# A change to a kernel

A Trainium2 kernel in raw Bass. Each change is traced through the code before it is run; then its result is given, and at the end why.

## The inputs

From the reference program:

~~~python
D_MODEL = 1024
BATCH = 1
SEQ = 1024
DEPTH = 1
D_MIX = D_MODEL
D_A = D_MIX // 2
D_B = D_MIX - D_A
CHUNK = 128
H_A = 4
HD_A = D_A // H_A
H_B = 4
HD_B = D_B // H_B
CONV_W = 31
D_FF = 4 * D_MODEL
IN_COLS = 2 * D_A + 2 * D_B
EPS = 1e-6
DEPTH_2 = 2
N_A_LAYERS = DEPTH_2 // 2
N_B_LAYERS = DEPTH_2 - N_A_LAYERS
QB = 128
DA_HEAD_DIM = 64
DA_HEADS = D_MODEL // (2 * DA_HEAD_DIM)
DA_QK = DA_HEADS * 2 * DA_HEAD_DIM
DA_V = DA_HEADS * 2 * DA_HEAD_DIM
DA_IN = 2 * DA_QK + DA_V + DA_V
LAMBDA_INIT = tuple(0.8 - 0.6 * math.exp(-0.3 * l) for l in range(N_A_LAYERS))
SB_HEAD_DIM = 64
SB_HEADS = D_MODEL // SB_HEAD_DIM
SB_W = SB_HEADS * SB_HEAD_DIM
SB_IN = SB_W + SB_W
ROPE_THETA = 500000.0
ROT_DIM = DA_HEAD_DIM // 4
RMS_EPS = 1e-6
_drawn_inputs = setup_inputs
def setup_inputs(seed=0):
    out = dict(first_inputs(seed))
    for name, value in second_inputs(seed + 1).items():
        if name != "x":
            out[name + "_2"] = value
    return out
def setup_inputs(seed=0):
    import zlib
    import numpy as np
    out = dict(_drawn_inputs(seed))
    spreads = {}
    factors = {'sgu_ln_g': 3.856,
     'sgu_ln_b': 8.0,
     'conv_ln_b': 4.939,
     'a_norm_2': 4.021,
     'a_q_norm_2': 8.0,
     'a_k_norm_2': 8.0,
     'a_lq1_2': 7.542,
     'a_lk1_2': 5.4,
     'a_lk2_2': 4.772,
     'a_subln_2': 6.245,
     'kv_norm_2': 7.005,
     'b_norm_2': 7.102}
    for name, (base, spread) in spreads.items():
        noise = np.random.default_rng([zlib.crc32(name.encode()), seed]).standard_normal(out[name].shape)
        drawn = base * np.exp(spread * noise) if base else spread * noise
        out[name] = __import__('jax').numpy.asarray(drawn.astype(out[name].dtype))
    for name, factor in factors.items():
        out[name] = (out[name] * factor).astype(out[name].dtype)
    return out
~~~

## The kernel

This version passes the check below. Parts that the changes do not touch are left out, as marked.

~~~python
import math
from contextlib import ExitStack
import concourse.bass as bass
from concourse import mybir
F32 = mybir.dt.float32
F16 = mybir.dt.float16
BF16 = mybir.dt.bfloat16
I32 = mybir.dt.int32
ALU = mybir.AluOpType
ACT = mybir.ActivationFunctionType
AX = mybir.AxisListType
P = 128
S = 1024
D = 1024
NT = S // P
# ... lines 16 to 31 left out
    def up(self, *key, by=1):
        self.n += by
        self.value[key] = self.n
        return self.sem, by
# ... lines 36 to 40 left out
    def then_inc(self, sem, by):
        return self
class Program:
    def __init__(self, engine=None):
        self.engine, self.passed = engine, {}
    def wait_ge(self, sem, value):
        if sem and self.passed.get(sem.name, 0) < value:
            self.passed[sem.name] = value
            if self.engine:
                self.engine.wait_ge(sem, value)
    def matmul(self, *a, **k):
        return self.engine.matmul(*a, **k) if self.engine else Nothing()
# ... lines 53 to 71 left out
        return self.engine.scalar_tensor_tensor(out=out, in0=in0, scalar=scalar, in1=in1, op0=op0, op1=op1)
# ... lines 73 to 86 left out
class Banks:
    def __init__(self, ps):
        self.aps = [ps[:, 512 * i:512 * i + 512] for i in range(8)]
        self.turn, self.place, self.held, self.before, self.emptied = 0, {}, {}, {}, {}
        self.among = range(8)
    def again(self):
        self.turn, self.held = 0, {}
    def take(self, key):
        i = self.among[self.turn % len(self.among)]
        self.turn += 1
        return self.take_at(key, i)
    def take_at(self, key, i):
        self.place[key], self.before[key] = i, self.held.get(i)
        self.held[i] = key
        return self.aps[i]
# ... lines 102 to 104 left out
        up = signal.up(*mark)
# ... lines 106 to 108 left out
    def free(self, key):
        return self.emptied.get(self.before[key], (None, 0))
# ... lines 111 to 142 left out
def block_kernel(nc, A):
    ctx = ExitStack()
    with ctx:
        def sb(name, shape, dt=F32):
            return ctx.enter_context(nc.sbuf_tensor(name, shape, dt))
# ... lines 148 to 187 left out
        PS = ctx.enter_context(nc.psum_tensor("PS", [P, 4096], F32))
        banks = Banks(PS)
# ... lines 190 to 192 left out
        ssc, minus_ssc, nothing = scl[:, 14:15], scl[:, 15:16], scl[:, 16:17]
# ... lines 194 to 255 left out
        def cols512(n):
            return slice(512 * n, 512 * n + 512)
# ... lines 258 to 286 left out
        FT = R2[:, 0:4096].rearrange("p (k n) -> p k n", k=4)
# ... lines 288 to 313 left out
        QT = R2[:, :].bitcast(F16).rearrange("p (t s k q) -> p t s k q", t=8, s=2, k=8)
        KTt = R3[:, 0:8192].bitcast(F16).rearrange("p (s k n) -> p s k n", s=2, k=8)
        VV = view_kt(R1)
        def qkb(u):
            return (R3[:, 4096:6144] if u < 16 else R1[:, 0:2048])[:, 512 * (u % 4):512 * (u % 4) + 512]
        GG = R0[:, :].rearrange("p (t d) -> p t d", t=8)
        EA = [WS[:, 1024 * i:1024 * i + 1024] for i in range(4)]
        E2 = [WS[:, 4096 + 1024 * i:5120 + 1024 * i] for i in range(3)]
        AT = [OV[:, 0:1024], WS[:, 7168:8192]]
        def ea(u):
            return RG[:, 512 * u:512 * u + 512] if u < 4 else EA[u % 4]
        def e2(u):
            return RG[:, 2048 + 512 * u:2560 + 512 * u] if u < 3 else E2[u % 3]
        X3 = view_kt(R3)
        K2 = R1[:, :].bitcast(F16).rearrange("p (s k n) -> p s k n", s=2, k=8)
        V2 = view_kt(R2)
        Q2 = R3[:, 0:8192].bitcast(F16).rearrange("p (s k n) -> p s k n", s=2, k=8)
        V2_BEFORE = [OV[:, 1024 * i:1024 * i + 1024] for i in range(2)]
        LEFT = [RG[:, 12288 + 1024 * i:13312 + 1024 * i] for i in range(4)] + [RG[:, 4096:5120]]
        TURNED = [OV[:, 0:1024], OV[:, 1024:2048], RG[:, 6144:7168], RG[:, 7168:8192]]
        gate_junk = RG[:, 5120:5632].bitcast(F16)
        later = dg[:, :, :].rearrange("p t q -> p (t q)").bitcast(BF16)
        def left(u):
            return LEFT[u % 5]
        def turned_at(u):
            return TURNED[u % 4]
        GT = [RG[:, 8192:12288], R0[:, 0:4096]]
        GATED = [R0[:, 4096:8192], R0[:, 0:4096]]
        def gate_at(i, g):
            return GT[i // 4].rearrange("p (k t q) -> p k t q", k=8, t=4)[:, 4 * g:4 * g + 4, i % 4, :]
        def gated_at(i, g):
            return GATED[i // 4].rearrange("p (k t q) -> p k t q", k=8, t=4)[:, 4 * g:4 * g + 4, i % 4, :]
        G2 = [("g2", c, mi, n) for n in range(2) for c in range(2) for mi in range(4)]
        HG = R3[:, 0:8192].bitcast(F16).rearrange("p (t g s k q) -> p t g s k q", t=8, g=2, s=2, k=4)
        def g_lhs(k, t, s):
            return HG[:, t, k // 4, s, k % 4, :]
        XB3 = view_kt(R1)
        OUT = [R2[:, 1024 * i:1024 * i + 1024] for i in range(8)]
        turned_taps = 16
        taps_order = ([(0, w) for w in range(1, 11)]
                      + [(m, w) for w in range(1, TAPS - 10) for m, w in ((0, w + 10), (1, w))]
                      + [(m, w) for w in range(1, 11) for m, w in ((1, w + 20), (2, w))]
                      + [(2, w) for w in range(11, TAPS)] + [(3, w) for w in range(turned_taps + 1, TAPS)])
        ao_order = [(c, n, mi) for c in range(2) for n in range(2) for mi in range(4)]
        out_order = [(n, c, mi) for n in range(2) for c in range(2) for mi in range(4)]
        half_first = [(mi, n) for n in range(2) for mi in range(4)]
        tile_first = [(mi, n) for mi in range(4) for n in range(2)]
        q_units = [(c, t) for c in range(2) for t in range(4)] + [(c, t) for c in range(2) for t in range(4, 8)]
        qk_units = [(0, c, t) for c, t in q_units] + [(1, c, t) for c in range(2) for t in range(NT)]
        da_groups = [(i, range(h, h + n)) for i in range(NT) for n in [(4, 2, 1, 1, 1, 1, 1, 1)[i]]
                     for h in range(0, 8, n)]
        da_first = sum(i < 4 for i, _ in da_groups)
        def da_bank(u, c):
            if u < da_first:
                return 2 * (u % 3) + c
            return 2 * ((da_first + 2 * (u - da_first) + c) % 3)
# ... lines 370 to 378 stand in the diff
            return ls[:, 64 * c + 8 * i + h:64 * c + 8 * i + h + n]
        sb_groups = [(i, [*range(h, h + n, 2), *range(h + 1, h + n, 2)]) for i in range(NT)
                     for n in [(8, 4, 2, 2, 1, 1, 1, 1)[i]] for h in range(0, 16, n)]
        sb_last = {i: max(u for u, (j, _) in enumerate(sb_groups) if j == i) for i in range(NT)}
        sb_steps = [[u] for u, (i, _) in enumerate(sb_groups) if i < 4]
        sb_steps += [[u, u + 1] for u in range(len(sb_steps), len(sb_groups), 2)]
        sb_pieces = range(28, 36)
        sb_sums = {max(z for z, us in enumerate(sb_steps) if sb_groups[us[0]][0] == i) + 4: i for i in range(7)}
        def piece(a, z):
            at = 512 * (z - sb_pieces[0])
            return a[:, at:at + 512]
        def sb_pitch(i):
            return (128, 256, 512, 512)[i] if i < 4 else 1024
        def sb_scores(u):
            i, hs = sb_groups[u]
            z = PS[:, 1024 * (u % 2):1024 * (u % 2) + len(hs) * sb_pitch(i)]
            return z.rearrange("p (h k) -> p h k", h=len(hs))[:, :, 0:width(i)]
        def by_head(buffer, u):
            i, hs = sb_groups[u]
            return buffer[:, 0:len(hs) * width(i)].rearrange("p (h k) -> p h k", h=len(hs))
        def halves(n):
            return [(s, 512 * s, min(512, n - 512 * s)) for s in range((n + 511) // 512)]
        def sb_halves(u):
            i, hs = sb_groups[u]
            return halves(len(hs) * width(i))
        def width(i):
            return 128 * (i + 1)
        sb_units = [(u, s) for us in sb_steps for u in us for s, _, _ in sb_halves(u)]
        def down_order(c, n):
            return [("down", c, mi, n) for mi in range(8)]
        ff_middle = {c: down_order(c - 2, 0) + down_order(c - 2, 1) for c in range(2, 8)}
        ff_end = [down_order(6, 0), down_order(7, 0), down_order(6, 1) + down_order(7, 1)]
        def tensor(e):
            full = sig("bank_full")
            def product_t(i, m, n, rhs, key, bank=None, ready=None, between=None):
                b = banks.take(key) if bank is None else banks.take_at(key, bank)
                e.wait_ge(*sig("weight").at(i))
                e.wait_ge(*banks.free(key))
                last = 3 if w_wide(i) else 7
                for k in range(last + 1):
                    if between and k == 4:
                        between()
                    if ready:
                        e.wait_ge(*ready(k))
                    for ws, hs in ((0, 0), (0, 1), (1, 0)):
                        mm = e.matmul(b, w_half(i, ws)[:, k, 128 * m:128 * m + 128], rhs(k, n, hs),
                                      start=(k == 0 and ws + hs == 0), stop=(k == last and ws == 1))
                mm.then_inc(*full.up(*key))
                last_product[i] = key
            def product_n(i, t, key, ready=None, bank=None, lhs=h_lhs):
                b = banks.take(key) if bank is None else banks.take_at(key, bank)
                e.wait_ge(*sig("weight").at(i))
                e.wait_ge(*banks.free(key))
                for k in range(8):
                    if ready:
# ... lines 434 to 439 left out
            def bound(i):
                b = banks.take(("bound", i))
                e.wait_ge(*sig("w_peak").at(i))
                e.wait_ge(*banks.free(("bound", i)))
# ... lines 444 to 451 left out
            def sums(name, n):
                b = banks.take(("sums", name, n))
                e.wait_ge(*sig("square_sum").at(name, n, 7))
                e.wait_ge(*banks.free(("sums", name, n)))
# ... lines 456 to 460 left out
            def spread(*key):
                b = banks.take(("spread",) + key)
                e.wait_ge(*sig("diagonal").at(*key))
                e.wait_ge(*banks.free(("spread",) + key))
                e.matmul(b, ones[:, :], dg[:, :, :].rearrange("p t q -> p (t q)"),
                         start=True, stop=True).then_inc(*full.up("spread", *key))
            def tokens(name, n, X, places, ks=range(8)):
                for k in ks:
                    b = banks.take_at((name, n, k), places[k])
                    e.wait_ge(*banks.free((name, n, k)))
# ... lines 471 to 476 left out
            def tokens_turned():
                e.wait_ge(*sig("diagonal").at("tokens"))
                for k in range(8):
                    b = banks.take_at(("ht", 0, k), k)
                    e.wait_ge(*banks.free(("ht", 0, k)))
# ... lines 482 to 485 left out
            def first_values():
                out = [banks.take_at(("val", m, 0), m) for m in range(2)]
                for q in range(4):
                    e.wait_ge(*sig("w_high").at(0, q))
                    for m in range(2):
                        if q == 0:
                            e.wait_ge(*banks.free(("val", m, 0)))
# ... lines 493 to 510 left out
            e.wait_ge(*banks.free(("cols",)))
# ... lines 512 to 520 left out
            for m in range(4):
# ... lines 522 to 524 left out
                if m == 0:
                    b = banks.take_at(("taps",), 7)
                    e.wait_ge(*sig("small_in").at("all"))
                    e.wait_ge(*banks.free(("taps",)))
# ... lines 529 to 531 left out
            for c in range(3):
                b = banks.take_at(("line", c), (4, 5, 1)[c])
                e.wait_ge(*sig("constants").at("ones"))
                e.wait_ge(*banks.free(("line", c)))
                e.matmul(b, ones[0:1, :], line_t[:, 512 * c:512 * c + 512],
                         start=True, stop=True).then_inc(*full.up("line", c))
            b = banks.take_at(("sgut",), 6)
            e.wait_ge(*sig("constants").at("sgu_w"))
            e.wait_ge(*banks.free(("sgut",)))
# ... lines 541 to 549 left out
            for h in range(4):
                for n in range(2):
                    b = banks.take(("sgu", h, n))
                    e.wait_ge(*sig("constants").at("sgu_b"))
                    e.wait_ge(*banks.free(("sgu", h, n)))
# ... lines 555 to 557 left out
                    for c in range(4):
                        t = 4 * n + c
                        e.wait_ge(*sig("v_norm").at(t))
                        mm = e.matmul(b[:, 128 * c:128 * c + 128], V[:, t, 128 * h:128 * h + 128], sguK[:, h, :],
                                      start=False, stop=True, skip_group_check=True)
                    mm.then_inc(*full.up("sgu", h, n))
            def convolve(ws):
                for w in ws:
                    for n in range(2):
                        key = ("cent", 3, n)
                        if w == 0:
                            banks.take_at(key, 6 + n)
                            e.wait_ge(*banks.free(key))
# ... lines 571 to 574 left out
            def centre(mi):
                for n in range(2):
# ... lines 577 to 579 left out
                    if mi < 3:
                        e.wait_ge(*banks.free(key))
                    e.matmul(b, cent, MIX[:, 4 + mi, cols512(n)],
                             start=(mi < 3), stop=True).then_inc(*full.up("cent", mi, n))
            def centre_sums(mi):
                b = banks.take(("csum", mi))
                e.wait_ge(*banks.free(("csum", mi)))
# ... lines 587 to 593 left out
            def centre_spread(mi):
                for n in range(2):
                    key = ("spread", "mix", n, mi)
                    b = banks.take_at(key, banks.place[("cent", 3, 0)]) if (mi, n) == (3, 1) else banks.take(key)
                    e.wait_ge(*sig("diagonal").at("mix", n, mi))
                    e.wait_ge(*banks.free(("spread", "mix", n, mi)))
                    e.matmul(b, ones[:, :], DGM[n].rearrange("p t q -> p (t q)"),
                             start=True, stop=True).then_inc(*full.up("spread", "mix", n, mi))
            def out_part(part, n, c, mi, ks=range(4), bank=None):
                key = ("out", part, n, c, mi)
                i = 4 + c
                if 0 in ks:
                    b = banks.take(key) if bank is None else banks.take_at(key, bank)
                    e.wait_ge(*sig("weight").at(i))
                    e.wait_ge(*banks.free(key))
                else:
                    b = banks.ap(key)
                for k in ks:
                    if part:
# ... lines 613 to 615 left out
                    for ws, hs in ((0, 0), (0, 1), (1, 0)):
                        mm = e.matmul(b, w_half(i, ws)[:, 4 * part + k, 128 * mi:128 * mi + 128],
                                      MH[part][:, hs, k, cols512(n)],
# ... lines 619 to 657 left out
            def up(c):
                for z, (mi, n) in enumerate(half_first):
                    if c == 0 and z == 2:
                        spread("norm2", 1)
                    product_t(UP[c], mi, n, h_rhs, ("up", c, mi, n), ready=h_ready("norm2", n),
                              between=(lambda: sums("norm2", 1)) if (c, z) == (0, 1) else None)
            def up_seven(c):
                i = UP[c]
                for p in (1, 2, 6, 5, 7, 4, 3):
                    for m in range(2):
                        key = ("up", c, p, m)
                        if p in (1, 2, 5, 4):
                            b = banks.take(key)
                            e.wait_ge(*sig("weight").at(i))
                            e.wait_ge(*banks.free(key))
# ... lines 673 to 680 left out
                        for k in range(4):
                            for ws, hs in ((0, 0), (0, 1), (1, 0)):
                                mm = e.matmul(b, seven_w(p, ws)[:, k, 128 * m:128 * m + 128], seven_h(p, k, hs),
                                              start=(p in (1, 2, 5, 4) and k + ws + hs == 0), stop=(k == 3 and ws == 1),
                                              skip_group_check=p in (6, 7, 3))
# ... lines 686 to 693 left out
            for c in range(2, 8):
                for key in ff_middle[c]:
                    down(key)
                up_seven(c)
            for key in ff_end[0] + ff_end[1]:
                down(key)
            for j, key in enumerate(ff_end[2]):
                if j == 6:
                    sums("final", 0)
                if j == 8:
                    spread("a_norm_2", 0)
                down(key)
            def qk_turn(u):
                b = banks.take(("qt", u))
                e.wait_ge(*sig("rotated").at(u))
                e.wait_ge(*banks.free(("qt", u)))
                for h in range(4):
                    mm = e.transpose(b[:, 128 * h:128 * h + 128], qkb(u)[:, 128 * h:128 * h + 128], ident[:, :])
                mm.then_inc(*full.up("qt", u))
            for u, (which, c, t) in enumerate(qk_units):
                if u == 3:
                    sums("final", 1)
                if u == 4:
                    spread("a_norm_2", 1)
                if u in (7, 10):
                    spread("final_g", u // 10)
                feed(22 + 2 * which + c, t + 1)
                product_n(22 + 2 * which + c, t, ("qk", u), ready=h_ready("a_norm_2", t // 4))
                if u > 2:
                    qk_turn(u - 3)
            for c in range(2):
                for t in range(NT):
                    feed(26 + c, t + 1)
                    product_n(26 + c, t, ("vv", c, t))
                    if c == 0 and t < 3:
                        qk_turn(29 + t)
            for t in range(NT - 1):
                if t == 2:
                    bound(30)
                for c in range(2):
                    product_n(28 + c, t, ("gg", t, c), bank=6 + c if t == NT - 2 else None)
            def finish_turn(i, g, bank=None):
                b = banks.take(("ot", i, g)) if bank is None else banks.take_at(("ot", i, g), bank)
                e.wait_ge(*(sig("o_gated_pool").at(7) if i == 7 else sig("o_gated_dve").at(i, g if i < 4 else 1)))
                e.wait_ge(*banks.free(("ot", i, g)))
                for k in range(4):
                    at = 512 * g + 128 * k
                    mm = e.transpose(b[:, 128 * k:128 * k + 128], GG[:, i, at:at + 128], ident[:, :])
                mm.then_inc(*full.up("ot", i, g))
            e.wait_ge(*sig("constants").at("identity"))
            e.wait_ge(*sig("bank_dve").at("qt", 31))
            def scores(u):
                i, hs = da_groups[u]
                w = width(i)
                def mask(c, x, first):
# ... lines 749 to 772 stand in the diff
                mm.then_inc(*full.up("za", u, 1))
            def turn_a(v, part):
                if 0 <= v < N and part < len(halves(da_width(v))):
                    s, at, n = halves(da_width(v))[part]
                    b = banks.take_at(("ta", v, s), 6)
                    e.wait_ge(*sig("joined_a").at(v))
                    e.wait_ge(*banks.free(("ta", v, s)))
                    for x in range(0, n, 128):
                        mm = e.transpose(b[:, x:x + 128], ea(v)[:, at + x:at + x + 128], ident[:, :])
                    mm.then_inc(*full.up("ta", v, s))
            N = len(da_groups)
            scores(0)
            scores(1)
            product_n(28, NT - 1, ("gg", NT - 1, 0), bank=6)
            scores(2)
            product_n(29, NT - 1, ("gg", NT - 1, 1), bank=7)
            for u in range(2, N + 4):
                if u == 2:
                    scores(3)
                if 4 <= u < N:
                    scores(u)
                turn_a(u - 3, 0)
                if u == N + 3:
                    for i in range(4):
                        finish_turn(i, 0, i)
                if u >= 4:
                    v = u - 4
                    i, hs = da_groups[v]
                    for x, h in enumerate(hs):
                        if h % 4 == 0:
                            banks.take_at(("pva", i, h // 4), 7)
                            e.wait_ge(*banks.free(("pva", i, h // 4)))
                            e.wait_ge(*sig("bank_act").at("vv", 1, NT - 1))
                        bo = banks.ap(("pva", i, h // 4))
                        for j in range(i + 1):
                            at = width(i) * x + 128 * j
                            e.wait_ge(*sig("turned_a").at(v, at // 512))
                            mm = e.matmul(bo[:, 128 * (h % 4):128 * (h % 4) + 128], AT[v % 2][:, at:at + 128],
                                          VV[:, j, 128 * h:128 * h + 128], start=(j == 0), stop=(j == i))
                    mm.then_inc(*full.up("pva", i, hs[-1]))
                turn_a(u - 3, 1)
                if u == N + 3:
                    for i in range(4):
                        finish_turn(i, 1, (i + 4) % 6)
            for z, (c, n, mi) in enumerate(ao_order):
                if z in (2, 3):
                    for i in (2 * z, 2 * z + 1):
                        finish_turn(i, 0)
                        finish_turn(i, 1)
                if z == 13:
                    sums("kv_norm_2", 0)
                if z == 14:
                    spread("kv_norm_2", 0)
                if z == 4:
                    banks.turn = 0
                product_t(30 + c, mi, n, h_rhs, ("ao", c, mi, n), bank=(2, 3, 4, 5)[z] if z < 4 else None,
                          ready=lambda k: sig("bank_dve").at("ot", 4 * n + 3, 1 if n else k // 4))
            for c in range(2):
# ... lines 831 to 849 left out
            def gate_bound(first, last, bank):
                key = ("gate_bound", first)
                b = banks.take_at(key, bank)
                e.wait_ge(*sig("g_peak").at(last - 1))
                e.wait_ge(*banks.free(key))
# ... lines 855 to 857 left out
            def scores(groups):
                items = []
                for u in groups:
                    i, hs = sb_groups[u]
                    for q in range(0, len(hs) * sb_pitch(i), 512):
                        banks.take_at(("zb", u, q), 2 * (u % 2) + q // 512)
                        e.wait_ge(*banks.free(("zb", u, q)))
# ... lines 865 to 867 left out
                for two in range(0, len(items), 2):
                    pair = items[two:two + 2]
                    w = width(pair[0][1])
                    for q in range(0, w, 512):
                        n = min(512, w - q)
                        for a, b in ((0, 0), (0, 1), (1, 0)):
                            for u, i, h, z in pair:
                                pr = slice(64 * (h % 2), 64 * (h % 2) + 64)
                                mm = e.matmul(z[:, q:q + n], Q2[pr, a, h // 2, 128 * i:128 * i + 128],
                                              K2[pr, b, h // 2, q:q + n], start=(a + b == 0), stop=(a == 1))
                                if (a, q + n, two + 2) == (1, w, len(items)) and (len(groups) == 2 or h % 2):
                                    mm.then_inc(*full.up("zb", u))
            def turn(u, s):
                _, at, n = sb_halves(u)[s]
                b = banks.take_at(("tb", u, s), 4 + sb_units.index((u, s)) % 2)
                e.wait_ge(*sig("scanned").at(u))
                e.wait_ge(*banks.free(("tb", u, s)))
# ... lines 885 to 894 left out
            def multiply(work):
                for u, i, x, h, j in work:
                    g = h // 8
                    if h % 8 == 0 and j == 0:
                        banks.take_at(("pvb", i, g), 6 + g)
                        e.wait_ge(*banks.free(("pvb", i, g)))
# ... lines 901 to 925 left out
            def last_halves(t, c):
                e.wait_ge(*sig("weight").at(40 + c))
                for x in range(2):
                    b = banks.take(("fo", t, c, x))
                    e.wait_ge(*banks.free(("fo", t, c, x)))
# ... lines 931 to 935 left out
            for c in range(2):
                for t in range(NT):
# ... lines 938 to 941 left out
                    e.wait_ge(*banks.free(("xr", t, c)))
# ... lines 943 to 951 left out
        def vector(e):
# ... lines 953 to 1327 left out
            def out_scale(part, c):
                if part:
# ... lines 1330 to 1335 left out
            def out_residual(part, n, c, mi):
                key = ("out", part, n, c, mi)
                e.wait_ge(*full.at(*key))
                x = XT[:, 4 * c + mi, cols512(n)]
                e.scalar_tensor_tensor(x, banks.ap(key), col(31 + c) if part else w_scale(4 + c), x, ALU.mult,
# ... lines 1341 to 1390 left out
            def up(c):
                for z in range(8):
                    if c == 0 and z == 1:
                        inverse("norm2", 1)
                        diagonal(("norm2", 0), ("norm2", 1), 4)
                    if c == 0 and z in (2, 3):
                        normalize("norm2", 1, XT, lambda k: SQ2n[:, k, :], range(4 * z - 8, 4 * z - 4))
                    feed(UP[c], z + 1)
                    if c == 0 and z in (5, 6):
                        token_sum({5: 1, 6: 3}[z])
                    if c == 1 and z in (1, 2, 5):
                        sum_low({1: 3, 2: 1, 5: 4}[z])
                    if c == 1 and z in (2, 3):
                        token_sum({2: 2, 3: 4}[z])
                    if z == 0:
                        h_scale(UP[c], "norm2")
                    for y in range(z + 1) if c == 0 and z == 3 else [z] if c or z > 3 else []:
                        ff_square(c, y)
                e.wait_ge(*sig("ff_square").last())
                e.tensor_reduce(col(112 + c % 2), col(96 + 8 * (c % 2), 8), AX.X,
                                ALU.max).then_inc(*sig("ff_peak").up(c))
            def up_sum(c, p, m):
                mi, n = {2: (m, 0), 5: (2 + m, 1), 4: (2 + m, 0), 3: (m, 1)}[p]
                held = FT[:, mi, cols512(n)] if p != 5 else FT[:, mi, cols512(0)]
# ... lines 1415 to 1418 left out
                e.tensor_tensor(FT[:, mi, cols512(n)], banks.ap(key), held, ALU.add).then_inc(*up)
# ... lines 1420 to 1482 left out
                e.tensor_tensor(st[:, 16 + c:20 + c], st[:, 16 + c:20 + c], banks.ap(("sums", "final", n))[:, 4:8],
                                ALU.mult).then_inc(*banks.empty([("sums", "final", n)], sig("bank_dve"), "final", n))
# ... lines 1485 to 1572 left out
            for c in range(2):
                for t in range(NT):
                    feed(26 + c, t + 1)
                    if c == 0 and t < 3:
                        qk_low(29 + t)
                    if t == 0:
                        h_scale(26 + c, "a_norm_2")
            def gate_peak(t):
                e.wait_ge(*sig("gg_gain").at(t))
                e.tensor_reduce(col(32 + t), GG[:, t, :], AX.X, ALU.max, apply_absolute_value=True).then_inc(*step.up())
            for t in range(NT):
                if t == 0:
                    h_scale(28, "a_norm_2")
                    h_scale(29, "a_norm_2")
                    measure(30)
                if t == 2:
                    factor(30)
                if t == 3:
                    convert_low(30)
                if t < NT - 2:
                    gate_peak(t)
            def finish_tile(i):
                r3 = rs[:, 32 + 8 * (i % 4):40 + 8 * (i % 4)].rearrange("p (h o) -> p h o", o=1).broadcast_to([P, 8, P])
                o3 = GG[:, i, :].rearrange("p (h e) -> p h e", h=8)
                e.wait_ge(*sig("o_rs").at(i // 4))
                e.tensor_tensor(o3, o3, r3, ALU.mult).then_inc(*sig("o_gated_dve").up(i, 1))
            def finish_half(i, g):
                r = 32 + 8 * i + 4 * g
                r3 = rs[:, r:r + 4].rearrange("p (h o) -> p h o", o=1).broadcast_to([P, 4, P])
                o3 = GG[:, i, cols512(g)].rearrange("p (h e) -> p h e", h=4)
                e.wait_ge(*sig("o_rs").at(0))
                e.tensor_tensor(o3, o3, r3, ALU.mult).then_inc(*sig("o_gated_dve").up(i, g))
            def finish_mean(bt4):
                l1, m = l_sum(0, 4 * bt4, 0, 32), oss2[:, 32 * bt4:32 * bt4 + 32]
                e.wait_ge(*sig("exp").at(da_first - 1 if bt4 == 0 else len(da_groups) - 1, 1))
                e.tensor_tensor(l1, l1, l1, ALU.mult).then_inc(*step.up())
                e.wait_ge(*step.last())
                e.wait_ge(*sig("o_sum").at(4 * bt4 + 3, 1))
                e.scalar_tensor_tensor(m, l1, EPS * P, m, ALU.mult, ALU.add).then_inc(*sig("o_mean").up(bt4))
            def finish_root(bt4):
                e.wait_ge(*sig("o_root").at(bt4))
                if bt4:
                    e.wait_ge(*sig("o_gated_dve").at(3, 1))
                e.reciprocal(rs[:, 32:64], st[:, 32:64]).then_inc(*sig("o_rs").up(bt4))
            def finish_factor():
                e.wait_ge(*sig("o_top").at())
                e.tensor_scalar(col(124), col(124), math.sqrt(P), None, ALU.mult).then_inc(*step.up())
                e.wait_ge(*step.last())
                power(col(61), col(125), col(124)).then_inc(*sig("o_factor").up())
            def finish_low(i, g):
                key = ("ot", i, g)
                e.wait_ge(*sig("o_high").at(i, g))
                low_half(HT[:, i, g, 0, :, :], HT[:, i, g, 1, :, :],
                         banks.ap(key).rearrange("p (k q) -> p k q", k=4), col(125)).then_inc(
                    *banks.empty([key], sig("bank_dve"), *key))
            def top(u, sides):
# ... lines 1629 to 1635 stand in the diff
                    out = m.rearrange("p (c h) -> p c h", c=2)
                e.wait_ge(*full.at("za", u, sides[-1]))
                if len(sides) == 1:
                    z = da_scores(u, c)
                    if c == 0:
                        e.wait_ge(*full.at("ta", u - 4, halves(da_width(u - 4))[-1][0]))
                    e.wait_ge(*sig("top_a").at(u - 1, 1))
                    spare = ea(u).bitcast(BF16) if c == 0 else scaled_scores
                    e.tensor_tensor_reduce(spare[:, 0:n * w], z, nothing.broadcast_to([P, n * w]), minus_ssc, 3.0e38,
                                           ALU.add, ALU.min, mx[:, m:m + 1]).then_inc(*sig("top_a").up(u, c))
                    return
                e.tensor_reduce(out, z, AX.X, ALU.max, negate=True).then_inc(*sig("top_a").up(u, sides[-1]))
            N = len(da_groups)
            def join_factors(v):
                i, hs = da_groups[v]
                n = 2 if len(hs) == 1 else len(hs)
                at = 8 * (v // 2 % 2 if len(hs) == 1 else v % 2)
                ri, ro = oss[:, at:at + n], oss[:, at + 4:at + 4 + n]
                e.wait_ge(*sig("exp").at(v + 1 if len(hs) == 1 else v, 1))
                e.reciprocal(ri, l_sum(1, i, hs[0], n)).then_inc(*step.up())
                e.wait_ge(*step.last())
                e.scalar_tensor_tensor(ro, l_sum(0, i, hs[0], n), lamt[:, 5:6], ri, ALU.mult,
                                       ALU.mult).then_inc(*step.up())
                e.wait_ge(*step.last())
            def join_sides(v):
                i, hs = da_groups[v]
                w = width(i)
                a, a2 = ea(v), e2(v)
                at = 4 + (8 * (v // 2 % 2) + v % 2 if len(hs) == 1 else 8 * (v % 2))
                for x in range(len(hs)):
                    ax = a[:, w * x:w * x + w]
                    join = e.scalar_tensor_tensor(ax, a2[:, w * x:w * x + w], oss[:, at + x:at + x + 1], ax, ALU.mult,
                                                  ALU.add)
                join.then_inc(*sig("joined_a").up(v))
            for u in range(N + 5):
                if u < da_first:
                    top(u, (0, 1))
                elif u < N:
                    top(u, (0,))
                    top(u, (1,))
                if 2 <= u < N + 2:
                    if len(da_groups[u - 2][1]) > 1 or u % 2 == 0:
                        join_factors(u - 2)
                    join_sides(u - 2)
                if 4 <= u < N + 4 and da_groups[u - 4][1][-1] % 4 == 3:
                    i, hs = da_groups[u - 4]
                    g = hs[-1] // 4
                    gg = GG[:, i, cols512(g)]
                    c0 = 8 * i + 4 * g
                    e.wait_ge(*full.at("pva", i, hs[-1]))
                    e.wait_ge(*sig("gg_gain").at(i))
                    e.wait_ge(*sig("o_square").at(i, g))
                    e.tensor_tensor(gg, banks.ap(("pva", i, g)), gg, ALU.mult).then_inc(
                        *banks.empty([("pva", i, g)], sig("o_out"), i, g))
                    e.tensor_reduce(oss2[:, c0:c0 + 4], sqb.rearrange("p (h e) -> p h e", h=4), AX.X,
                                    ALU.add).then_inc(*sig("o_sum").up(i, g))
# ... lines 1692 to 1865 left out
        def scalar(e):
            full = sig("bank_full")
            def convert(i):
# ... lines 1869 to 1872 left out
                if i == 31:
                    e.wait_ge(*full.at("pva", NT - 1, 7))
                    e.wait_ge(*sig("joined_a").at(len(da_groups) - 1))
# ... lines 1876 to 2100 left out
            def up(c):
                for z in range(8):
                    if c == 0 and z == 1:
                        root("norm2", 1)
                    if c == 0 and z in (2, 3):
                        normalize("norm2", 1, lambda k: SQ2n[:, k, :], range(4 * z - 8, 4 * z - 4))
                    feed(UP[c], z + 1)
                    for y in range(z + 1) if c == 0 and z == 3 else [z] if c or z > 3 else []:
                        ff_relu(c, y)
                    if c == 0 and z == 4:
                        total(7)
                    if c == 1 and z in (0, 1, 4):
                        sum_high({0: 3, 1: 1, 4: 4}[z])
# ... lines 2114 to 2230 left out
                if u == 12:
                    spill()
                qk_square(u)
                if u > 2:
                    qk_high(u - 3)
                which, c, t = qk_units[u]
                feed(22 + 2 * which + c, t + 1)
            for c in range(2):
                for t in range(NT):
                    feed(26 + c, t + 1)
                    if c == 0 and t < 3:
                        qk_high(29 + t)
                    e.wait_ge(*sig("spilled").at())
                    e.wait_ge(*full.at("vv", c, t))
                    e.wait_ge(*sig("w_scale").at(26 + c, 0))
                    e.activation(VV[:, t, cols512(c)], banks.ap(("vv", c, t)), ACT.Copy, scale=w_scale(26 + c)).then_inc(
                        *banks.empty([("vv", c, t)], sig("bank_act"), "vv", c, t))
            def gate_silu(t):
                for c in range(2):
                    key = ("gg", t, c)
                    e.wait_ge(*full.at("gg", t, 1))
                    e.wait_ge(*sig("w_scale").at(28 + c, 0))
                    e.activation(GG[:, t, cols512(c)], banks.ap(key), ACT.Silu, scale=w_scale(28 + c)).then_inc(
                        *banks.empty([key], sig("bank_act"), *key))
            for t in range(NT - 1):
                if t == 3:
                    convert(30)
                gate_silu(t)
            e.activation(lamt[:, 7:8], epst[:, 0:1], ACT.Exp).then_inc(*sig("table").up())
            def finish_high(i, g):
                key = ("ot", i, g)
                e.wait_ge(*sig("o_factor").at())
                e.wait_ge(*full.at("ot", i, g))
                e.activation(HT[:, i, g, 0, :, :], banks.ap(key).rearrange("p (k q) -> p k q", k=4),
                             ACT.Copy, scale=col(125)).then_inc(*sig("o_high").up(i, g))
            def finish_root(bt4):
                e.wait_ge(*sig("o_mean").at(bt4))
                if bt4:
                    e.wait_ge(*sig("o_rs").at(0))
                e.activation(st[:, 32:64], oss2[:, 32 * bt4:32 * bt4 + 32], ACT.Sqrt, scale=1.0 / P).then_inc(*sig("o_root").up(bt4))
            def turned(v, part):
                if 0 <= v < N and part < len(halves(da_width(v))):
                    s, at, n = halves(da_width(v))[part]
                    e.wait_ge(*full.at("ta", v, s))
                    if v >= 2:
                        i, hs = da_groups[v - 2]
                        e.wait_ge(*full.at("pva", i, hs[-1]))
                    e.copy(AT[v % 2][:, at:at + n], banks.ap(("ta", v, s))[:, 0:n]).then_inc(
                        *banks.empty([("ta", v, s)], sig("turned_a"), v, s))
            def exp(u, c):
                i, hs = da_groups[u]
                w = width(i)
                out = ea(u) if c == 0 else e2(u)
                e.wait_ge(*sig("top_a").at(u, c) if u >= da_first else sig("top_a").at(u, 1))
                if c == 0 and u >= 4:
# ... lines 2286 to 2292 stand in the diff
                    e.wait_ge(*sig("constants").at("ssc"))
                    e.activation(m, m, ACT.Copy, scale=ssc).then_inc(*sig("top_scaled").up(u, c))
                    e.wait_ge(*sig("top_scaled").at(u, c))
                for x, h in enumerate(hs):
                    j = da_scale(u, c, x)
                    ex = e.activation(out[:, w * x:w * x + w], da_scores(u, c)[:, w * x:w * x + w], ACT.Exp,
                                      bias=mx[:, j:j + 1], scale=ssc, accum_out=l_sum(c, i, h))
                ex.then_inc(*banks.empty(held, sig("exp"), u, c))
            N = len(da_groups)
            for u in range(N + 5):
                if u == 0:
                    e.wait_ge(*sig("weight").at(30))
                if u < N:
                    exp(u, 0)
                if u == N:
                    finish_root(0)
                turned(u - 3, 1)
                if 4 <= u < N + 4 and da_groups[u - 4][1][-1] % 4 == 3:
                    i, hs = da_groups[u - 4]
                    g = hs[-1] // 4
                    bo = banks.ap(("pva", i, g))
                    e.wait_ge(*full.at("pva", i, hs[-1]))
                    if (i, g) != (0, 0):
                        e.wait_ge(*(sig("o_sum").at(i, 0) if g else sig("o_sum").at(i - 1, 1)))
                    e.activation(sqb, bo, ACT.Square).then_inc(*sig("o_square").up(i, g))
                if u < N:
                    exp(u, 1)
                if da_first <= u < da_first + 8:
                    j = u - da_first
                    e.wait_ge(*sig("raw").at(31))
                    if j:
                        e.wait_ge(*sig("raw_sum").at(j - 1))
                    e.activation(rp_half, w_raw(31)[:, 512 * j:512 * j + 512], ACT.Abs,
                                 accum_out=col(112 + j)).then_inc(*sig("raw_sum").up(j))
                if u == 2:
                    gate_silu(NT - 1)
                    e.wait_ge(*sig("table").at())
                    e.activation(lamt[:, 7:8], epst[:, 0:1], ACT.Exp)
                if u >= 2:
                    turned(u - 2, 0)
                for x in {N + 2: range(4), N + 3: range(4, 8)}.get(u, ()):
                    finish_high(x % 4, x // 4)
            finish_root(1)
            convert(31)
            for z, (c, n, mi) in enumerate(ao_order):
                if z in (2, 3):
                    for i in (2 * z, 2 * z + 1):
                        finish_high(i, 0)
                        finish_high(i, 1)
                if z == 13:
                    root("kv_norm_2", 0)
                square("kv_norm_2", n, 4 * c + mi, X3, sig("bank_dve").at("ao", c, mi, n))
                feed(30 + c, z % 8 + 1)
                if z >= 14:
                    normalize("kv_norm_2", 0, lambda k: SQ2[:, k, :], range(4 * z - 56, 4 * z - 52),
                              full.at("ao", 1, 3, 0))
# ... lines 2349 to 2423 left out
            def one_minus(u):
                i, hs = sb_groups[u]
                g, held = hs[0] // 8, [("zb", u, q) for q in range(0, len(hs) * sb_pitch(i), 512)]
# ... lines 2427 to 2430 left out
                e.activation(by_head(left(u), u), sb_scores(u), ACT.Sigmoid, scale=nsc[:, g:g + 1]).then_inc(
                    *banks.empty(held, sig("one_minus"), u))
# ... lines 2433 to 2506 left out
            def up(c):
                for z in range(8 if c < 2 else 14):
                    feed(UP[c], z + 1)
                e.wait_ge(*sig("ff_peak").at(c))
                across(col(121 + c % 2), col(112 + c % 2)).then_inc(*sig("ff_top").up(c))
# ... lines 2512 to 2576 left out
        def sync(e):
# ... lines 2578 to 2609 left out
            e.wait_ge(*sig("bank_full").at("za", len(da_groups) - 1, 1))
# ... lines 2611 to 2622 left out
            for c in range(2):
                for t in range(NT):
                    for x in range(2) if (t, c) == (NT - 1, 1) else [None]:
                        at = cols512(c) if x is None else slice(512 * c + 256 * x, 512 * c + 256 * x + 256)
# ... lines 2627 to 2632 left out
        def qk_dst(u, s):
            which, c, t = qk_units[u]
            return QT[:, t, s, 4 * c:4 * c + 4, :] if which == 0 else KTt[:, s, 4 * c:4 * c + 4, 128 * t:128 * t + 128]
# ... lines 2636 to 2664 left out
    row, col = i[:, None], i[None, :]
# ... lines 2666 to 2693 left out
~~~

## The check

Each version is built for the chip and then run in the instruction-level simulator with its race detector on. The run must end, and the outputs must be finite and agree with the reference within bounds. A version can fail by a data race, a semaphore race, a deadlock, NaN or inf, wrong values, a read of memory that it has not written, or a refusal by the build. The simulator fills memory that was never written with NaN and refuses most reads of bytes that still belong to an earlier tile.

## Change 1, to the kernel above

~~~diff
--- before.py
+++ after.py
@@ -370,9 +370,16 @@
         def da_width(u):
             i, hs = da_groups[u]
             return len(hs) * 128 * (i + 1)
+        def da_wide(u):
+            return da_groups[u][0] in (4, 5)
+        def da_place(u, c):
+            return 1536 * (u % 2) + c * da_width(u) if da_wide(u) else 512 * da_bank(u, c)
         def da_scores(u, c):
-            b = da_bank(u, c)
-            return PS[:, 512 * b:512 * b + da_width(u)]
+            return PS[:, da_place(u, c):da_place(u, c) + da_width(u)]
+        def da_held(u, c):
+            if da_wide(u):
+                return [3 * (u % 2) + b for b in ((0,), (1, 2))[c]]
+            return [da_bank(u, c) + q // 512 for q in range(0, da_width(u), 512)]
         def da_scale(u, c, x=0):
             return 8 * (u % 4) + c * len(da_groups[u][1]) + x
         def l_sum(c, i, h, n=1):
@@ -749,24 +756,29 @@
                     z = da_scores(u, c)[:, w * x:w * x + w]
                     return e.matmul(z[:, w - 128:w], identb[:, :], maskb[:, :], start=first, stop=not first,
                                     skip_group_check=True)
+                wide = da_wide(u)
                 for c in range(2):
-                    for q in range(0, da_width(u), 512):
-                        banks.take_at(("za", u, c, q), da_bank(u, c) + q // 512)
-                        e.wait_ge(*banks.free(("za", u, c, q)))
-                    if c == 0:
+                    for b in da_held(u, c):
+                        banks.take_at(("za", u, c, b), b)
+                        e.wait_ge(*banks.free(("za", u, c, b)))
+                    if c == wide:
                         mask(0, 0, True)
+                parts = [[(q, min(512, w - q))] * 2 for q in range(0, w, 512)]
+                if wide:
+                    cut = 1024 - w
+                    parts = [[(0, 512), (cut, w - cut)], [(512, w - 512), (0, cut)]]
                 for x, h in enumerate(hs):
                     if x:
                         mask(0, x, True)
                     z = [da_scores(u, c)[:, w * x:w * x + w] for c in range(2)]
-                    for q in range(0, w, 512):
-                        n = min(512, w - q)
+                    for part in parts:
                         for a, b in ((0, 0), (0, 1), (1, 0)):
-                            for c in range(2):
+                            for c, (q, n) in enumerate(part):
                                 pr = slice(64 * c, 64 * c + 64)
                                 masked = c == 0 and q + n == w
+                                begun = masked or (wide and c == 1 and q == 0)
                                 mm = e.matmul(z[c][:, q:q + n], QT[pr, i, a, h, :], KTt[pr, b, h, q:q + n],
-                                              start=(a + b == 0 and not masked), stop=(a == 1), skip_group_check=masked)
+                                              start=(a + b == 0 and not begun), stop=(a == 1), skip_group_check=begun)
                                 if masked and a == 1 and h == hs[-1]:
                                     mm.then_inc(*full.up("za", u, 0))
                     mm = mask(1, x, False)
@@ -1629,7 +1641,7 @@
                 n, w = len(da_groups[u][1]), width(da_groups[u][0])
                 c, m = sides[0], da_scale(u, sides[0])
                 if len(sides) == 2:
-                    b = 512 * da_bank(u, 0)
+                    b = da_place(u, 0)
                     z = PS[:, b:b + 1024].rearrange("p (c k) -> p c k", c=2)[:, :, 0:n * w]
                     z = z.rearrange("p c (h k) -> p c h k", h=n)
                     m = mx[:, m:m + 2 * n]
@@ -2286,7 +2298,7 @@
                     e.wait_ge(*full.at("ta", u - 4, halves(da_width(u - 4))[-1][0]))
                 if c == 1 and u >= 3:
                     e.wait_ge(*sig("joined_a").at(u - 3))
-                held = [("za", u, c, q) for q in range(0, da_width(u), 512)]
+                held = [("za", u, c, b) for b in da_held(u, c)]
                 if c == 0 and u < da_first:
                     m = da_scale(u, c)
                     m = mx[:, m:m + len(hs) * 2]
~~~

### Trace

1. Hunks in order.
 - Hunk 1 adds `da_wide` (tiles i = 4, 5), `da_place` and `da_held`, and redefines `da_scores`. This moves the PSUM columns and bank keys of the score groups.
 - Hunk 2 rewrites the `scores(u)` waits, the place of `mask(0, 0, True)`, the split of each score row into `parts`, and the `start`/`skip_group_check` flags.
 - Hunk 3 takes the two-sided `top` base from `da_place`.
 - Hunk 4 takes the `exp` release list from `da_held`.
 - No semaphore is added or removed.

2. Group numbers. `da_groups` has 2, 4, 8, 8 groups for i = 0..3, so `da_first` = 22. Tiles 4..7 have 8 each, so N = 54. Wide groups are u = 22..29 (w = 640) and u = 30..37 (w = 768), one head each.
 - u = 22: base column 0. Side 0 is [0, 640), side 1 is [640, 1280).
 - u = 23: base 1536. Side 0 is [1536, 2176), side 1 is [2176, 2816).
 - u = 37: base 1536. Side 0 is [1536, 2304), side 1 is [2304, 3072).
 Each group holds three banks, 0..2 or 3..5, and the middle bank holds the tail of side 0 and the head of side 1. Before the change each side of these groups had its own two banks.

3. Does each matmul stay inside one bank?
 - w = 640: `cut` = 384. Part one is side 0 (0, 512) in bank 0 and side 1 (384, 256) at columns 1024..1280 in bank 2. Part two is side 0 (512, 128) at 512..640 and side 1 (0, 384) at 640..1024, both in bank 1.
 - w = 768: `cut` = 256. Part two is 512..768 and 768..1024, again both in bank 1.
 No output crosses a bank, and together the pieces cover both sides exactly.

4. Are the written-bits right in the shared bank? `mask(0, 0, True)` writes the last 128 columns of side 0 with start set, which clears bank 1's bits. Side 0's tail is `masked`, so it has no start. Side 1's piece with q = 0 has `begun` true, so it has no start either. Its bits are clear, so its (0, 0) product overwrites and the next two add. Bank 2 begins with start on side 1's first product, and `mask(1, x, False)` then adds at columns 2w-128..2w, inside bank 2. The values come out right.

5. Does the first write come before a bank is free? For a wide group `if c == wide` places the mask after the waits of both sides, so banks 0, 1 and 2 have all been waited for.
 - u = 22: banks 0 and 1 were held by u = 21 (2*(21%3) = 0) and bank 2 by u = 19 side 0.
 - u = 24 waits for bank 0 from `exp(22, 0)` and banks 1 and 2 from `exp(22, 1)`. `exp(22, 0)` also reads bank 1, but its increment on the same counter comes before that of `exp(22, 1)` on ScalarE's strict FIFO.
 - u = 38 (i = 6): `da_bank` gives 0 and 2, so banks 0, 1 and 2, 3. Bank 3 belongs to `("za", 37, 0, 3)`, freed by `exp(37, 0)`.
 Reuse across groups is covered.

6. Can the shorter rotation deadlock? `scores(u)` at tensor trip u now needs `exp(u-2, 1)`. That needs `top_a(u-2, 1)` and `joined_a(u-5)`. The ScalarE work before it needs `ta` of u-5 and `pva` of u-6, both issued at tensor trip u-2. `join_factors` waits for at most `exp(v+1, 1)`, one group further back. No cycle appears in the printed lines.

7. Within one wide group, is the shared bank safe between TensorE and VectorE? Take u = 22. The `full.up("za", u, 0)` increment sits on the product with `masked and a == 1`, which is side 0's (1, 0) product in part two. The next instruction in `for c, (q, n) in enumerate(part)` is side 1's (1, 0) product. It writes columns 640..1024 of bank 1, and nothing has signalled it yet.
 On VectorE, `top(u, (0,))` waits for `full.at("za", u, 0)`, for `ta` of u-4 and for `top_a(u-1, 1)`. It then reads columns 0..640, including 512..640 of bank 1. None of those waits covers side 1's last write. TensorE therefore writes bank 1, all partitions, with no order against a VectorE read of bank 1. The columns are disjoint, but the Trainium skill's PSUM page says a collision goes by bank and quadrant, not by address, and that the hardware does not arbitrate.

8. Does reading order close it? VectorE reads bank 0's 512 columns first, and the remaining TensorE write is only 384 columns. By time it would probably be done before VectorE reaches column 512. That is likelihood; no wait states it.

9. Same bank, VectorE against ScalarE. `exp(u, 0)` waits for `top_a(u, 0)`, not for `top_a(u, 1)`, because `u >= da_first`. It then reads columns 0..640. VectorE goes straight on to `top(u, (1,))`, which waits for `full.at("za", u, 1)` and `top_a(u-1, 1)` and reads 640..1280, beginning in bank 1. Nothing orders these two reads of bank 1. The same page counts a ScalarE read against a VectorE read as a collision. Under the former layout the two sides lay in different banks, so the overlap was harmless. The pair recurs for all 16 wide groups, and here the two instructions are meant to overlap.

10. Two row tiles. Side 0 uses partitions 0..63 of the contraction and side 1 uses 64..127, so they sit in different row groups. In part two their products alternate into bank 1. The Trainium skill's PSUM page says different row tiles may not access one bank at the same time and that software must keep them apart. Part one (banks 0 and 2) keeps them apart; part two does not, and queue order is no separation across row tiles of one tiling mode.

11. Hunks 3 and 4. For u < 22 `da_place(u, 0)` equals the former `512 * da_bank(u, 0)`. The `held` keys in `exp` match those taken in `scores`. These close.

12. Weighing. Numbers, flags, release keys and progress all hold. What fails is exclusive use of the middle bank inside one wide group: a TensorE write against the VectorE read at u = 22, met first, then the ScalarE and VectorE reads, and the paired row tiles. No printed wait orders any of them. The forecast is a PSUM bank conflict reported at the first wide group. The remaining doubt is whether the detector judges by bank or by bytes, since no bytes overlap.

Verdict before the run: it fails with a data race (chance of passing: 32 in 100).

### Result

The version failed with a data race.

~~~text
PsumBankConflict: PSUM bank conflict (core 0): PE WRITE(PS) and the earlier PE WRITE(PS) both use PSUM bank 1, partitions 0-31, and nothing orders them: the earlier instruction is PE instruction #6432 and engine PE is only synchronized with PE instructions through #6424. PSUM collision: two Tensor Engine matmuls from different row tiles (stationary operands at SBUF partitions 0 and 64, tiling mode 64x128) write the same PSUM bank quadrant (partitions 0-127 and 0-127) without ordering. The PE array runs different row tiles of one tiling mode concurrently; on trn2 this is NRT error 1004 (PSUM_COLLISION) at 4 or more fp32 columns per matmul and silently wrong sums at 1-2 columns.
Prior Instruction I-13781 :  PE Matmult out=[dt.float32@PS_set+512:[[4096, 128], [1, 128]]] in=[dt.float16@R3_set+512:[[16624, 64], [1, 128]], dt.float16@R2_set+8192:[[16384, 64], [1, 128]]] start_tensor_calc=False stop_tensor_calc=False tile_size=(64, 128) tile_position=(0, 0) 
Current Instruction I-13782 :  PE Matmult out=[dt.float32@PS_set+640:[[4096, 128], [1, 384]]] in=[dt.float16@R3_set+1063936:[[16624, 64], [1, 384]], dt.float16@R2_set+1056768:[[16384, 64], [1, 128]]] start_tensor_calc=False stop_tensor_calc=False tile_size=(64, 128) tile_position=(64, 0) 
~~~

## Trying a fix

Step 10 found this fault: I-13781 (row tile 0, `PS+512`) is side 0's tail and I-13782 (row tile 64, `PS+640`) side 1's head at u = 22, unordered in bank 1. Steps 7 and 9 name two other unordered pairs in bank 1, mended too.

~~~diff
--- before.py
+++ after.py
@@ -764,8 +764,8 @@
                     if c == wide:
                         mask(0, 0, True)
-                parts = [[(q, min(512, w - q))] * 2 for q in range(0, w, 512)]
+                parts = [[(c, q, min(512, w - q)) for c in range(2)] for q in range(0, w, 512)]
                 if wide:
                     cut = 1024 - w
-                    parts = [[(0, 512), (cut, w - cut)], [(512, w - 512), (0, cut)]]
+                    parts = [[(0, 0, 512), (1, cut, w - cut)], [(1, 0, cut)], [(0, 512, w - 512)]]
                 for x, h in enumerate(hs):
                     if x:
@@ -774,5 +774,5 @@
                     for part in parts:
                         for a, b in ((0, 0), (0, 1), (1, 0)):
-                            for c, (q, n) in enumerate(part):
+                            for c, q, n in part:
                                 pr = slice(64 * c, 64 * c + 64)
                                 masked = c == 0 and q + n == w
@@ -782,4 +782,7 @@
                                 if masked and a == 1 and h == hs[-1]:
                                     mm.then_inc(*full.up("za", u, 0))
+                                if begun and not masked and a == 1:
+                                    mm.then_inc(*full.up("za_head", u))
+                                    e.wait_ge(*full.at("za_head", u))
                     mm = mask(1, x, False)
                 mm.then_inc(*full.up("za", u, 1))
@@ -2294,5 +2297,5 @@
                 w = width(i)
                 out = ea(u) if c == 0 else e2(u)
-                e.wait_ge(*sig("top_a").at(u, c) if u >= da_first else sig("top_a").at(u, 1))
+                e.wait_ge(*sig("top_a").at(u, c) if u >= da_first and not da_wide(u) else sig("top_a").at(u, 1))
                 if c == 0 and u >= 4:
                     e.wait_ge(*full.at("ta", u - 4, halves(da_width(u - 4))[-1][0]))
~~~

Side 1's head now finishes before side 0's tail starts, and the tail's last product still signals `za`, so VectorE reads bank 1 after both. `exp(u, 0)` waits for `top_a(u, 1)`, which parts the two readers. The mask still clears bank 1 first. Sixteen more increments on `bank_full` shift its values through `up` and `at`. The new waits close no cycle; the left-out lines behind `at` are the main risk. Chance of passing: 84 in 100.

The patched version passed the check.

The run confirms that the patched version passes the whole check; it was not run on a chip. The patch cures the fault: `za_head` puts side 1's head before side 0's tail. No run tested the `top_a` hunk alone, so the need for it rests on the code. The shared bank stays, but its two row tiles no longer overlap there, and neither do `exp(u, 0)` and `top(u, (1,))` in a wide group.

## Why change 1 failed

The rule comes from the Trainium skill's PSUM page and the message: two matmuls from different row tiles of one tiling mode may not write one bank and quadrant at the same time, and queue order does not separate them.

Before the change `da_bank` gave each side of a group whose `w` exceeds 512 its own two banks, so the alternating products never met in one. The fault is not only the simulator's: the message names error 1004 on trn2 at four or more fp32 columns per matmul.

The trace in hindsight. Step 10 decided it. Two statements are false. Step 6 speaks of a shorter rotation in which `scores(u)` needs `exp(u-2, 1)`: at u = 22 bank 1 was last held by side 1 of u = 21, so `scores(22)` waits for `exp(21, 1)`. Between wide groups the former layout already made side 1 wait for `exp(u-1, 0)`, so the new rotation there is longer. Step 12 calls the "TensorE write against the VectorE read at u = 22" the one "met first"; the pair met first is the row-tile pair, on pass (0, 0), while step 7's signal comes only on pass (1, 0).

The result settles step 12's doubt for matmul pairs: columns 512..640 and 640..1024 are disjoint, so the check goes by bank. The engine overlaps in steps 7 and 9 were never reported by a run. The failing code orders neither. The patched version orders both, the first because side 1's head now precedes the `za` signal of side 0, the second by the later `top_a` wait.

To carry over. When a PSUM layout is packed so that two matmul streams share a bank, check the start partitions of their operands: different row tiles that write the same bank and quadrant with no wait between them can collide, even on disjoint columns and from one queue.
